# A change to a kernel

A Trainium2 kernel in Tile for eight cores. Each change is traced through the code before it is run; then its result is given, and at the end why.

## The reference

~~~python
import jax, jax.numpy as jnp
from jax import lax
import numpy as np
D_MODEL = 1024
BATCH = 1
SEQ = 2048
DEPTH = 1
HEAD_DIM = 64
CONV_HEADS = 6
CONV_DIM = CONV_HEADS * HEAD_DIM
FOURIER_HEADS = 4
FOURIER_DIM = FOURIER_HEADS * HEAD_DIM
POOL_WINDOWS = (2, 4, 8, 16)
POOL_GROUPS = len(POOL_WINDOWS)
POOL_GROUP_DIM = 96
POOL_DIM = POOL_GROUPS * POOL_GROUP_DIM
MIX_DIM = CONV_DIM + FOURIER_DIM + POOL_DIM
IN_PROJ_DIM = 3 * CONV_DIM + FOURIER_DIM + POOL_DIM
CONV_WIDTH = 3
D_FF = ((8 * D_MODEL // 3 + 255) // 256) * 256
EPS = 1e-6
kernel_name = "hybrid_conv_fourier_pool_encoder"
def rmsnorm(x, g):
    xf = x.astype(jnp.float32)
    y = xf * lax.rsqrt(jnp.mean(xf * xf, axis=-1, keepdims=True) + EPS)
    return (y * g.astype(jnp.float32)).astype(x.dtype)
def short_gated_conv(b_gate, c_gate, h, w_conv):
    u = c_gate * h
    up = jnp.pad(u, ((0, 0), (1, 1), (0, 0)))
    s = u.shape[1]
    conv = (w_conv[0] * up[:, 0:s] + w_conv[1] * up[:, 1:s + 1] + w_conv[2] * up[:, 2:s + 2])
    return b_gate * conv
def fourier_mix(u, w_f):
    b, s, _ = u.shape
    uh = u.astype(jnp.float32).reshape(b, s, FOURIER_HEADS, HEAD_DIM)
    f = jnp.real(jnp.fft.fft2(uh, axes=(1, 3), norm="ortho")).astype(u.dtype)
    y = jnp.einsum("bshd,hde->bshe", f, w_f)
    return y.reshape(b, s, FOURIER_DIM)
def multiscale_pool(u, w_p, scale):
    b, s, _ = u.shape
    ug = u.reshape(b, s, POOL_GROUPS, POOL_GROUP_DIM)
    uf = ug.astype(jnp.float32)
    cs = jnp.concatenate([jnp.zeros((b, 1, POOL_GROUPS, POOL_GROUP_DIM), jnp.float32),
                          jnp.cumsum(uf, axis=1)], axis=1)
    t = jnp.arange(s)
    outs = []
    for g, w in enumerate(POOL_WINDOWS):
        lo = jnp.clip(t - w // 2, 0, s)
        hi = jnp.clip(t + w // 2, 0, s)
        cnt = (hi - lo).astype(jnp.float32)[None, :, None]
        mean = (cs[:, hi, g] - cs[:, lo, g]) / cnt
        outs.append(mean - uf[:, :, g])
    pooled = jnp.stack(outs, axis=2).astype(u.dtype)
    y = jnp.einsum("bsgd,gde->bsge", pooled, w_p).reshape(b, s, POOL_DIM)
    return y * scale
def swiglu(x, w1, w3, w2):
    return (jax.nn.silu(x @ w1) * (x @ w3)) @ w2
def setup_float32(seed: int = 0) -> dict:
    key = jax.random.key(0)
    ks = jax.random.split(key, 16)
    f32 = jnp.float32
    nrm = lambda k, shape, fan: jax.random.normal(k, shape, f32) * (fan ** -0.5)
    return {
        "x": jax.random.normal(ks[0], (BATCH, SEQ, D_MODEL), f32),
        "g_mix": 1.0 + 0.02 * jax.random.normal(ks[1], (DEPTH, D_MODEL), f32),
        "w_in": nrm(ks[2], (DEPTH, D_MODEL, IN_PROJ_DIM), D_MODEL),
        "w_conv": nrm(ks[3], (DEPTH, CONV_WIDTH, CONV_DIM), CONV_WIDTH),
        "w_fourier": nrm(ks[4], (DEPTH, FOURIER_HEADS, HEAD_DIM, HEAD_DIM), HEAD_DIM),
        "w_pool": nrm(ks[5], (DEPTH, POOL_GROUPS, POOL_GROUP_DIM, POOL_GROUP_DIM), POOL_GROUP_DIM),
        "pool_scale": 1.0 + 0.02 * jax.random.normal(ks[6], (DEPTH, POOL_DIM), f32),
        "w_out": nrm(ks[7], (DEPTH, MIX_DIM, D_MODEL), MIX_DIM),
        "g_ffn": 1.0 + 0.02 * jax.random.normal(ks[8], (DEPTH, D_MODEL), f32),
        "w1": nrm(ks[9], (DEPTH, D_MODEL, D_FF), D_MODEL),
        "w3": nrm(ks[10], (DEPTH, D_MODEL, D_FF), D_MODEL),
        "w2": nrm(ks[11], (DEPTH, D_FF, D_MODEL), D_FF),
        "g_final": 1.0 + 0.02 * jax.random.normal(ks[12], (D_MODEL,), f32),
    }
def reference_float32(x, g_mix, w_in, w_conv, w_fourier, w_pool, pool_scale, w_out,
              g_ffn, w1, w3, w2, g_final):
    c0 = CONV_DIM
    for l in range(DEPTH):
        xn = rmsnorm(x, g_mix[l])
        z = xn @ w_in[l]
        b_gate = z[..., 0:c0]
        c_gate = z[..., c0:2 * c0]
        h = z[..., 2 * c0:3 * c0]
        u_f = z[..., 3 * c0:3 * c0 + FOURIER_DIM]
        u_p = z[..., 3 * c0 + FOURIER_DIM:]
        y_a = short_gated_conv(b_gate, c_gate, h, w_conv[l])
        y_b = fourier_mix(u_f, w_fourier[l])
        y_c = multiscale_pool(u_p, w_pool[l], pool_scale[l])
        y = jnp.concatenate([y_a, y_b, y_c], axis=-1)
        x = x + y @ w_out[l]
        x = x + swiglu(rmsnorm(x, g_ffn[l]), w1[l], w3[l], w2[l])
    return rmsnorm(x, g_final)
_drawn_inputs = setup_float32
def setup_float32(seed=0):
    import zlib
    import numpy as np
    out = dict(_drawn_inputs(seed))
    spreads = {}
    factors = {'g_mix': 2.682, 'pool_scale': 19.852, 'g_ffn': 20.891, 'g_final': 24.031}
    for name, (base, spread) in spreads.items():
        noise = np.random.default_rng([zlib.crc32(name.encode()), seed]).standard_normal(out[name].shape)
        drawn = base * np.exp(spread * noise) if base else spread * noise
        out[name] = __import__('jax').numpy.asarray(drawn.astype(out[name].dtype))
    for name, factor in factors.items():
        out[name] = (out[name] * factor).astype(out[name].dtype)
    return out
def setup_inputs():
    return {k: jnp.asarray(v).astype(jnp.bfloat16) for k, v in setup_float32(0).items()}
def reference(**inputs):
    out = reference_float32(**{k: v.astype(jnp.float32) for k, v in inputs.items()})
    return jax.tree.map(lambda v: v.astype(jnp.bfloat16), out)
~~~

## The kernel

This version passes the check below. Lines that stand in the diff are not repeated here, as marked.

~~~python
import numpy as np
import ml_dtypes
import concourse.bass as bass
import concourse.tile as tile
from concourse import mybir
from concourse.replica_groups import get_cc_xor_peer_info
BF = mybir.dt.bfloat16
F32 = mybir.dt.float32
AF = mybir.ActivationFunctionType
ALU = mybir.AluOpType
S, D, FF = 2048, 1024, 2816
NCORE = 8
# ... lines 13 to 32 stand in the diff
    cs = np.zeros((128, 256), np.float32)
    for h in range(2):
# ... lines 35 to 73 stand in the diff
    out = outs[0][0]
    pid = nc.partition_id()
    groups = [list(range(NCORE))]
    mm = nc.tensor.matmul
    V, A, G = nc.vector, nc.scalar, nc.gpsimd
    def after(inst, dep, sync=True):
        cls = mybir.DependencyClass.Sync if sync else mybir.DependencyClass.NoSync
        tc.add_manual_dep(
            inst.ins, dep.ins.name, mybir.DependencyInfo(cls, mybir.DependencyReason.DATA), reason="order"
        )
    with (
        tc.sbuf_pool(name="keep", bufs=1) as keep,
        tc.sbuf_pool(name="wff", bufs=1) as wff,
        tc.psum_pool(name="ps", bufs=8) as pp,
        tc.manual_schedule(engines={mybir.EngineType.PE, mybir.EngineType.SP}),
# ... lines 89 to 263 stand in the diff
            csb = s1.tile([128, 258], F32, name="csb", bufs=3)
# ... lines 265 to 278 stand in the diff
            t0 = s1.tile([128, 256], F32, name="t0", bufs=3)
            V.tensor_tensor(u[:], csbs[c][:], b[:, 0:258], ALU.mult)
            A.activation(t0[:], u[:, 0:256], AF.Copy, scale=prm[:, 16 + c : 17 + c])
# ... lines 282 to 402 stand in the diff
        fins, off = [], 0
        for i, (r0, n) in enumerate(chunks):
            w = D * n // 128
            fins.append(wff.tile([128, 7, w], BF, name=f"fin{i}", offset=off))
            off += 7 * w * 2
        gcm = tc.collective(replica_groups=groups, shared_outs=[f[:] for f in fins], sems=len(chunks))
        cc = gcm.__enter__()
        cc.wait_entry_barrier(synchronizes=[f[:] for f in fins])
        outv = out.rearrange("(r q) n -> r q n", r=8)
        def gather(i, src):
            r0, n = chunks[i]
            h = 128 // n
            w = D // h
            dst, sem = fins[i], cc.sems[i]
            last = i == len(chunks) - 1
            engs = [mybir.EngineType.Pool, mybir.EngineType.SP] + ([mybir.EngineType.Activation] if last else [])
            for arm in tc.SwitchCoreId(engs):
                rank = arm.logical % 8
                base = arm.logical - rank
                peer = [get_cc_xor_peer_info(base + r, r, node_id_4=arm.node_id_4) for r in range(8)]
                if rank:
                    cc.remote_dma(
                        dst[:, rank - 1, :],
                        src,
                        remote_sem=sem,
                        pid=peer[rank].peer_pid,
                        routing_id=peer[rank].peer_routing_id,
                        dma_engine_mask=peer[rank].peer_dma_mask,
                    )
                else:
                    nc.sync.dma_start(out[r0 : r0 + n, :].rearrange("q (j c) -> j q c", j=h), src)
                    total = sum(bin(p.peer_dma_mask).count("1") for p in peer[1:])
                    cc.wait_inc(sem, total, acquire=[dst[:]])
                    for j in range(h):
                        eng = A if last and j % 2 else nc.sync
                        eng.dma_start(
                            outv[1:8, r0 : r0 + n, w * j : w * j + w].rearrange("r q n -> q r n"),
                            dst[n * j : n * j + n],
                        )
        def finish(i, b):
            h = 128 // chunks[i][1]
            w = D // h
            c0 = 16 + 2 * i
            pc = bank()
            mm(pc[:, 0:1], comb[:, (h - 2) * 64 : (h - 2) * 64 + 128], st[:, c0 : c0 + 1], start=True, stop=True)
            A.activation(st[:, c0 + 1 : c0 + 2], pc[:, 0:1], AF.Sqrt, bias=epst[:])
            ob = s2.tile([128, w], BF, name=f"ob{i}")
            V.reciprocal(st[:, 26 + i : 27 + i], st[:, c0 + 1 : c0 + 2])
            V.scalar_tensor_tensor(ob[:], b[:, 0:w], st[:, 26 + i : 27 + i], gfin[h][:], ALU.mult, ALU.mult)
            gather(i, ob[:])
        prev = None
# ... lines 454 to 460 stand in the diff
                    mm(
                        b[n * j : n * j + n, 0:w],
# ... lines 463 to 474 stand in the diff
        gcm.__exit__(None, None, None)
        s2cm.__exit__(None, None, None)
~~~

## The check

Each version is built for the chip and then run in the instruction-level simulator with its race detector on. The run must end, and the outputs must be finite and agree with the reference within bounds. A version can fail by a data race, a semaphore race, a deadlock, NaN or inf, wrong values, a read of memory that it has not written, or a refusal by the build. The simulator fills memory that was never written with NaN and refuses most reads of bytes that still belong to an earlier tile. Tile gives a tile its slot at its first write; tiles of one tag take their slots in the order in which the code first writes them, while other ready work may be reordered; a deadlock over slots is found when the kernel is built.

## Change 1, to the kernel above

~~~diff
--- before.py
+++ after.py
@@ -13,20 +13,22 @@
 ROWS = S // NCORE
 EPS = 1e-6
 WINS = (2, 4, 8, 16)
-HALO = 8
-BAND = 136
 def input_shard_spec():
     return {}
 def _tables():
     bf = ml_dtypes.bfloat16
+    dft = np.zeros((NCORE, 128, 3072), np.float32)
     s = np.arange(1024)
-    dft = np.zeros((NCORE, 128, 8, 512), np.float32)
     for r in range(NCORE):
-        for par in range(2):
-            k = 256 * r + 2 * np.arange(128) + par
-            ph = 2 * np.pi * ((s[:, None] * k[None, :]) % S) / S
+        for cls in (0, 2):
+            k = 256 * r + 4 * np.arange(64) + cls
+            ph = 2 * np.pi * ((s[:512, None] * k[None, :]) % S) / S
             m = np.concatenate([np.cos(ph), np.sin(ph)], 1)
-            dft[r, :, :, 256 * par : 256 * par + 256] = m.reshape(8, 128, 256).transpose(1, 0, 2)
+            dft[r, :, 256 * cls : 256 * cls + 512] = m.reshape(4, 128, 128).transpose(1, 0, 2).reshape(128, 512)
+        k = 256 * r + 2 * np.arange(128) + 1
+        ph = 2 * np.pi * ((s[:, None] * k[None, :]) % S) / S
+        m = np.concatenate([np.cos(ph), np.sin(ph)], 1)
+        dft[r, :, 1024:] = m.reshape(8, 128, 256).transpose(1, 0, 2).reshape(128, 2048)
     c = np.arange(64)
     th = 2 * np.pi * ((c[:, None] * c[None, :]) % 64) / 64
     nrm = 1.0 / np.sqrt(S * 64.0)
@@ -35,39 +37,35 @@
         cs[64 * h : 64 * h + 64, 64 * h : 64 * h + 64] = np.cos(th) * nrm
         cs[64 * h : 64 * h + 64, 128 + 64 * h : 128 + 64 * h + 64] = -np.sin(th) * nrm
     small = np.concatenate([np.eye(128, dtype=np.float32), cs], 1)
-    band = np.zeros((NCORE, 128, 4, 2, BAND), np.float32)
-    bandh = np.zeros((NCORE, 16, 1032), np.float32)
-    bandh[:, :, 1024] = 1.0
-    bandh[0, :8, 1024] = 0.0
-    bandh[7, 8:, 1024] = 0.0
+    ptab = np.zeros((NCORE, 128, 56), np.float32)
+    ch = np.arange(384).reshape(3, 128).T
+    win = np.array(WINS)[ch // 96]
     for r in range(NCORE):
-        for g, w in enumerate(WINS):
-            full = np.zeros((272, 256), np.float32)
-            for t in range(256):
-                T = 256 * r + t
-                lo, hi = max(T - w // 2, 0), min(T + w // 2, S)
-                for q in range(lo, hi):
-                    full[q - 256 * r + 8, t] = 1.0 / (hi - lo)
-                full[t + 8, t] -= 1.0
-            band[r, :, g, 0] = full[8:136, 0:BAND]
-            band[r, :, g, 1] = full[136:264, 256 - BAND :]
-            bandh[r, 0:8, 256 * g : 256 * g + 256] = full[0:8]
-            bandh[r, 8:16, 256 * g : 256 * g + 256] = full[264:272]
+        for side in range(2):
+            for e in range(8):
+                T = 256 * r + 248 * side + e
+                cnt = np.minimum(T + win // 2, S) - np.maximum(T - win // 2, 0)
+                ptab[r, :, side * 8 + e : 48 : 16] = win / cnt
+        for j in range(3):
+            for i in range(2):
+                w = WINS[j + i]
+                ptab[r, :, 48 + 2 * j + i] = np.where(win[:, j] == w, 1.0 / w, 0.0)
+        ptab[r, :, 54] = 1.0
+    ptab[0, :8, 54] = 0.0
+    ptab[7, 8:16, 54] = 0.0
     return (
-        dft.reshape(NCORE * 128, 4096).astype(bf),
+        dft.reshape(NCORE * 128, 3072).astype(bf),
         small.astype(bf),
         np.concatenate([np.tile(np.eye(n, dtype=np.float32), (128 // n, 128 // n)) for n in (64, 32)], 1),
-        band.reshape(NCORE * 128, 8 * BAND).astype(bf),
-        bandh.reshape(NCORE * 16, 1032).astype(bf),
+        ptab.reshape(NCORE * 128, 56),
     )
 def kernel(tc: tile.TileContext, ins: dict, outs: list) -> None:
     nc = tc.nc
-    dft_np, small_np, comb_np, band_np, bandh_np = _tables()
+    dft_np, small_np, comb_np, ptab_np = _tables()
     dft_d = nc.inline_tensor(dft_np, name="dft_tab")
     small_d = nc.inline_tensor(small_np, name="small_tab")
     comb_d = nc.inline_tensor(comb_np, name="comb_tab")
-    band_d = nc.inline_tensor(band_np, name="band_tab")
-    bandh_d = nc.inline_tensor(bandh_np, name="bandh_tab")
+    ptab_d = nc.inline_tensor(ptab_np, name="pool_tab")
     x = ins["x"][0]
     w_in, w_out = ins["w_in"][0], ins["w_out"][0]
     w1, w3, w2 = ins["w1"][0], ins["w3"][0], ins["w2"][0]
@@ -89,175 +87,207 @@
     ):
         def bank(name="bank"):
             return pp.tile([128, 512], F32, name=name, tag="bank")
-        x1b = keep.tile([128, 2, D], BF, name="x1b")
-        xnT2 = keep.tile([128, 8, ROWS], BF, name="xnT2")
+        x1T = keep.tile([128, 8, ROWS], BF, name="x1T")
+        xg = keep.tile([128, 8, ROWS], BF, name="xg")
+        rb2 = keep.tile([128, ROWS], F32, name="rb2")
         ident = keep.tile([128, 128], BF, name="ident")
         comb = keep.tile([128, 256], F32, name="comb")
-        epst = keep.tile([128, 1], F32, name="epst")
         prm = keep.tile([128, 32], F32, name="prm")
         gfin = {h: keep.tile([128, D // h], BF, name=f"gfin{h}") for h in (2, 4)}
         st = keep.tile([128, 40], F32, name="st")
         neghalf = keep.tile([128, 1], F32, name="neghalf")
-        diag = keep.tile([128, 2, 128], BF, name="diag")
-        def rstd(dst, ss, n=128):
-            V.tensor_scalar(ss, ss, EPS, None, ALU.add)
-            G.tensor_tensor(dst, ss, neghalf[:n, :], ALU.pow)
+        epst = keep.tile([128, 1], F32, name="epst")
+        onesb = keep.tile([128, 128], BF, name="onesb")
         s1cm = tc.sbuf_pool(name="stage1", bufs=1)
         s1 = s1cm.__enter__()
         warm = s1.tile([128, 512], BF, name="warm", tag="wb1")
         V.memset(warm[:], 0.0)
         V.memset(neghalf[:], -0.5)
         V.memset(epst[:], EPS)
+        A.activation(st[:, 38:39], neghalf[:], AF.Square)
         ones = s1.tile([128, 128], F32, name="ones")
         V.memset(ones[:], 1.0)
+        V.memset(onesb[:], 1.0)
         xs = s1.tile([128, 2, D], BF, name="xs")
         xh = s1.tile([16, D], BF, name="xh")
         prow = s1.tile([8, 128], BF, name="prow")
-        prow2 = s1.tile([17, 128], BF, name="prow2")
-        pscr = s1.tile([4, 96], BF, name="pscr")
-        bandh = s1.tile([16, 1032], BF, name="bandh")
-        A.dma_start(ident[:], small_d[:, 0:128])
-        A.dma_start(prow[:], ins["g_mix"].rearrange("o (k p) -> (o k) p", p=128))
+        prow2 = s1.tile([20, 128], BF, name="prow2")
+        ptab = s1.tile([128, 56], F32, name="ptab")
+        wf = s1.tile([128, 8, 256], BF, name="wf", tag="wf")
+        wp = s1.tile([128, 8, 384], BF, name="wp")
+        wbt = [s1.tile([128, 8, 384], BF, name=f"wb{i}", tag=f"wb{i}") for i in range(3)]
+        wpbd = s1.tile([128, 3, 384], BF, name="wpbd")
+        wfb = s1.tile([128, 2, 128], BF, name="wfb")
+        cs = s1.tile([128, 256], BF, name="cs")
+        w_in_v = w_in.rearrange("(k p) n -> p k n", p=128)
+        A.dma_start(wf[:, 0:4, :], w_in_v[:, 0:4, 1152:1408])
+        G.dma_start(ident[:], small_d[:, 0:128])
+        G.dma_start(prow[:], ins["g_mix"].rearrange("o (k p) -> (o k) p", p=128))
         for t in range(2):
             nc.sync.dma_start(xs[:, t, :], x[bass.ds(pid * ROWS + 128 * t, 128), :])
         A.dma_start(xh[0:8, :], x[bass.ds(((pid + 7) % 8) * ROWS + 248, 8), :])
         A.dma_start(xh[8:16, :], x[bass.ds(((pid + 1) % 8) * ROWS, 8), :])
-        A.dma_start(bandh[:], bandh_d[bass.ds(pid * 16, 16), :])
-        wf = s1.tile([128, 8, 256], BF, name="wf", tag="wf")
-        wp = s1.tile([128, 8, 384], BF, name="wp")
-        wbt = [s1.tile([128, 8, 384], BF, name=f"wb{i}", tag=f"wb{i}") for i in range(3)]
-        w_in_v = w_in.rearrange("(k p) n -> p k n", p=128)
-        nc.sync.dma_start(wf[:], w_in_v[:, :, 1152:1408])
-        nc.sync.dma_start(wp[:], w_in_v[:, :, 1408:1792])
-        band = s1.tile([128, 4, 2, BAND], BF, name="band")
-        nc.sync.dma_start(
-            band[:], band_d[bass.ds(pid * 128, 128), :].rearrange("p (g a b) -> p g a b", g=4, a=2)
-        )
+        nc.sync.dma_start(wf[:, 4:8, :], w_in_v[:, 4:8, 1152:1408])
+        for q in range(2):
+            nc.sync.dma_start(wp[:, 4 * q : 4 * q + 4, :], w_in_v[:, 4 * q : 4 * q + 4, 1408:1792])
+        A.dma_start(ptab[:], ptab_d[bass.ds(pid * 128, 128), :])
         nc.sync.dma_start(wbt[1][:], w_in_v[:, :, 384:768])
-        wpl = s1.tile([96, 4, 96], BF, name="wpl")
-        nc.sync.dma_start(wpl[:], ins["w_pool"][0].rearrange("g d e -> d g e"))
+        G.memset(wpbd[:], 0.0)
+        G.memset(wfb[:], 0.0)
+        wpv = ins["w_pool"][0]
+        for g in range(4):
+            a = 96 * g
+            while a < 96 * g + 96:
+                e = min(96 * g + 96, (a // 128 + 1) * 128)
+                i = a // 128
+                G.dma_start(
+                    wpbd[a - 128 * i : e - 128 * i, i, 96 * g : 96 * g + 96], wpv[g, a - 96 * g : e - 96 * g, :]
+                )
+                a = e
         nc.sync.dma_start(prow2[0:8, :], ins["g_ffn"].rearrange("o (k p) -> (o k) p", p=128))
         nc.sync.dma_start(prow2[8:17, :], ins["w_conv"][0].rearrange("w (k p) -> (w k) p", p=128))
-        nc.sync.dma_start(pscr[:], ins["pool_scale"].rearrange("o (k p) -> (o k) p", p=96))
+        nc.sync.dma_start(prow2[17:20, :], ins["pool_scale"].rearrange("o (k p) -> (o k) p", p=128))
         nc.sync.dma_start(wbt[2][:], w_in_v[:, :, 768:1152])
-        wfb = s1.tile([128, 2, 128], BF, name="wfb")
-        G.memset(wfb[:], 0.0)
-        wfv = ins["w_fourier"][0].rearrange("(c h) d e -> h d c e", h=2)
-        for h in range(2):
-            nc.sync.dma_start(wfb[64 * h : 64 * h + 64, :, 64 * h : 64 * h + 64], wfv[h])
-        nc.sync.dma_start(wbt[0][:], w_in_v[:, :, 0:384])
-        cs = s1.tile([128, 256], BF, name="cs")
-        nc.sync.dma_start(cs[:], small_d[:, 128:384])
-        nc.sync.dma_start(comb[:], comb_d[:, :])
         wb_ = bank()
         for i in range(8):
             mm(wb_[:], warm[:, 0:128], warm[:], start=True, stop=True)
         pt = bank()
         mm(pt[:, 0:8], prow[:], ident[0:8, 0:8], start=True, stop=True)
         V.tensor_copy(prm[:, 0:8], pt[:, 0:8])
+        xT = s1.tile([128, 8, ROWS], BF, name="xT")
         xnT = s1.tile([128, 8, 272], BF, name="xnT")
-        xhT = s1.tile([128, 8, 16], BF, name="xhT")
-        junk = s1.tile([128, D], BF, name="junk")
+        junk = s1.tile([128, D], BF, name="junk", tag="M")
         dg = s1.tile([128, 2, 128], F32, name="dg")
         dgh = s1.tile([16, 16], F32, name="dgh")
+        def rstd(dst, ss, n=128):
+            V.tensor_scalar(ss, ss, EPS, None, ALU.add)
+            G.tensor_tensor(dst, ss, neghalf[:n, :], ALU.pow)
+        tb = []
+        for t in range(2):
+            for q in range(2):
+                b = bank()
+                tb.append(b)
+                for i in range(4):
+                    k = 4 * q + i
+                    mm(b[:, 128 * i : 128 * i + 128], xs[:, t, 128 * k : 128 * k + 128], ident[:], start=True, stop=True)
+                if (t, q) == (0, 1):
+                    for i in range(4):
+                        A.activation(
+                            xnT[:, 4 + i, 8:136], b[:, 128 * i : 128 * i + 128], AF.Copy, scale=prm[:, 4 + i : 5 + i]
+                        )
+                else:
+                    V.tensor_tensor(
+                        xnT[:, 4 * q : 4 * q + 4, 8 + 128 * t : 136 + 128 * t],
+                        b[:].rearrange("p (k n) -> p k n", n=128),
+                        prm[:, 4 * q : 4 * q + 4].unsqueeze(2).to_broadcast([128, 4, 128]),
+                        ALU.mult,
+                    )
         for t in range(2):
             A.activation(junk[:], xs[:, t, :], AF.Square, scale=1.0 / 32, accum_out=st[:, t : t + 1])
             rstd(st[:, 4 + t : 5 + t], st[:, t : t + 1])
+        A.activation(junk[0:16, :], xh[:], AF.Square, scale=1.0 / 32, accum_out=st[0:16, 2:3])
+        rstd(st[0:16, 6:7], st[0:16, 2:3], 16)
+        V.tensor_scalar(st[0:16, 7:8], st[0:16, 6:7], ptab[0:16, 54:55], None, ALU.mult)
+        V.tensor_scalar(dgh[:], ident[0:16, 0:16], st[0:16, 7:8], None, ALU.mult)
+        for t in range(2):
             V.tensor_scalar(dg[:, t, :], ident[:], st[:, 4 + t : 5 + t], None, ALU.mult)
             for q in range(2):
-                b = bank()
-                for i in range(4):
-                    k = 4 * q + i
-                    mm(b[:, 128 * i : 128 * i + 128], xs[:, t, 128 * k : 128 * k + 128], ident[:], start=True, stop=True)
-                V.tensor_tensor(
-                    xnT[:, 4 * q : 4 * q + 4, 8 + 128 * t : 136 + 128 * t],
-                    b[:].rearrange("p (k n) -> p k n", n=128),
-                    prm[:, 4 * q : 4 * q + 4].unsqueeze(2).to_broadcast([128, 4, 128]),
-                    ALU.mult,
+                V.tensor_copy(
+                    xT[:, 4 * q : 4 * q + 4, 128 * t : 128 * t + 128], tb[2 * t + q][:].rearrange("p (k n) -> p k n", n=128)
                 )
-        A.activation(junk[0:16, :], xh[:], AF.Square, scale=1.0 / 32, accum_out=st[0:16, 2:3])
-        rstd(st[0:16, 6:7], st[0:16, 2:3], 16)
-        V.tensor_scalar(st[0:16, 7:8], st[0:16, 6:7], bandh[:, 1024:1025], None, ALU.mult)
-        V.tensor_scalar(dgh[:], ident[0:16, 0:16], st[0:16, 7:8], None, ALU.mult)
-        b = bank()
+        U = s1.tile([128, 2, 256], BF, name="U")
+        every = s1.tile([128, 8, 512], BF, name="every", tag="every")
+        hb, ub0, ub1 = bank(), bank(), bank()
+        ub = (ub0, ub1)
+        for t in range(2):
+            for k in range(8):
+                mm(ub[t][:, 0:256], xnT[:, k, 8 + 128 * t : 136 + 128 * t], wf[:, k, :], start=k == 0, stop=k == 7)
+            U_i = V.tensor_scalar(U[:, t, :], ub[t][:, 0:256], st[:, 4 + t : 5 + t], None, ALU.mult)
         for k in range(8):
-            mm(b[:, 16 * k : 16 * k + 16], xh[:, 128 * k : 128 * k + 128], ident[0:16, 0:16], start=True, stop=True)
-        V.tensor_tensor(
-            xhT[:],
-            b[:, 0:128].rearrange("p (k n) -> p k n", n=16),
-            prm[:, 0:8].unsqueeze(2).to_broadcast([128, 8, 16]),
-            ALU.mult,
-        )
-        G.tensor_copy(xnT[:, :, 0:8], xhT[:, :, 0:8])
-        G.tensor_copy(xnT[:, :, 264:272], xhT[:, :, 8:16])
-        U = s1.tile([128, 2, 256], BF, name="U")
-        every = s1.tile([128, 8, 512], BF, name="every")
-        for t in range(2):
-            b = bank()
-            for k in range(8):
-                mm(b[:, 0:256], xnT[:, k, 8 + 128 * t : 136 + 128 * t], wf[:, k, :], start=k == 0, stop=k == 7)
-            V.tensor_scalar(U[:, t, :], b[:, 0:256], st[:, 4 + t : 5 + t], None, ALU.mult)
+            mm(hb[:, 16 * k : 16 * k + 16], xh[:, 128 * k : 128 * k + 128], ident[0:16, 0:16], start=True, stop=True)
+        for side in range(2):
+            V.tensor_tensor(
+                xnT[:, :, 264 * side : 264 * side + 8],
+                hb[:, 0:128].rearrange("p (k n) -> p k n", n=16)[:, :, 8 * side : 8 * side + 8],
+                prm[:, 0:8].unsqueeze(2).to_broadcast([128, 8, 8]),
+                ALU.mult,
+            )
         with tc.collective(replica_groups=groups, shared_outs=[every[:]], sems=1) as cc:
             cc.remote_dma_broadcast_einops(
                 every[:], U[:].rearrange("p a b -> p (a b)"), remote_sem=cc.sems[0], repeat="R p f -> S p R f"
             )
             cc.wait_inc(cc.sems[0], 16, acquire=[every[:]])
+        def proj(w, c, lo, n):
+            b = bank()
+            for k in range(8):
+                mm(b[:, 0:n], w[:, k, 128 * c : 128 * c + 128], xnT[:, k, lo : lo + n], start=k == 0, stop=k == 7)
+            return b
+        pb = [proj(wp, c, 0, 272) for c in range(3)]
         rb = s1.tile([128, 2, 272], F32, name="rb")
         b = bank()
-        mm(b[:, 256:272], ones[0:16, :], dgh[:], start=True, stop=True)
         for t in range(2):
             mm(b[:, 128 * t : 128 * t + 128], ones[:], dg[:, t, :], start=True, stop=True)
+        mm(b[:, 256:272], ones[0:16, :], dgh[:], start=True, stop=True)
         A.copy(rb[:, 0, 8:264], b[:, 0:256])
         A.copy(rb[:, 0, 0:8], b[:, 256:264])
         A.copy(rb[:, 0, 264:272], b[:, 264:272])
         A.activation(rb[:, 1, :], rb[:, 0, :], AF.Square)
-        upr = s1.tile([128, 2, 384], BF, name="upr")
-        uph = s1.tile([16, 384], BF, name="uph")
-        for t in range(2):
-            b = bank()
-            for k in range(8):
-                mm(b[:, 0:384], xnT[:, k, 8 + 128 * t : 136 + 128 * t], wp[:, k, :], start=k == 0, stop=k == 7)
-            hold = A.activation(upr[:, t, :], b[:, 0:384], AF.Copy, scale=st[:, 4 + t : 5 + t])
-        b = bank()
-        for k in range(8):
-            mm(b[0:16, 0:384], xhT[:, k, :], wp[:, k, :], start=k == 0, stop=k == 7)
-        A.activation(uph[:], b[0:16, 0:384], AF.Copy, scale=st[0:16, 7:8])
-        dft = s1.tile([128, 8, 512], BF, name="dft")
-        d = nc.sync.dma_start(dft[:], dft_d[bass.ds(pid * 128, 128), :].rearrange("p (k n) -> p k n", n=512))
-        after(d, hold)
-        wo = s1.tile([128, 5, D], BF, name="wo")
-        wop = s1.tile([96, 4, D], BF, name="wop")
-        nc.sync.dma_start(wo[:], w_out[0:640, :].rearrange("(k p) n -> p k n", p=128))
-        nc.sync.dma_start(wop[:], w_out[640:1024, :].rearrange("(k p) n -> p k n", p=96))
+        upT = s1.tile([128, 3, 272], F32, name="upT")
+        for c in range(3):
+            V.tensor_tensor(upT[:, c, :], pb[c][:, 0:272], rb[:, 0, :], ALU.mult)
+        S2 = s1.tile([128, 3, 272], F32, name="S2")
+        S4 = s1.tile([128, 3, 272], F32, name="S4")
+        S8 = s1.tile([128, 2, 272], F32, name="S8")
+        S16 = s1.tile([128, 272], F32, name="S16")
+        M = s1.tile([128, 3, ROWS], F32, name="M", tag="M")
+        poolT = s1.tile([128, 3, ROWS], BF, name="poolT")
+        V.tensor_tensor(S2[:, :, 1:272], upT[:, :, 0:271], upT[:, :, 1:272], ALU.add)
+        V.tensor_tensor(S4[:, :, 2:271], S2[:, :, 1:270], S2[:, :, 3:272], ALU.add)
+        V.tensor_tensor(S8[:, :, 4:269], S4[:, 1:3, 2:267], S4[:, 1:3, 6:271], ALU.add)
+        G.tensor_tensor(S16[:, 8:264], S8[:, 1, 4:260], S8[:, 1, 12:268], ALU.add)
+        mid = slice(8, 264)
+        for j, (lo, hi) in enumerate(
+            ((S2[:, 0, mid], S4[:, 0, mid]), (S4[:, 1, mid], S8[:, 0, mid]), (S8[:, 1, mid], S16[:, mid]))
+        ):
+            A.activation(M[:, j, :], lo, AF.Copy, scale=ptab[:, 48 + 2 * j : 49 + 2 * j])
+            V.scalar_tensor_tensor(M[:, j, :], hi, ptab[:, 49 + 2 * j : 50 + 2 * j], M[:, j, :], ALU.mult, ALU.add)
+        for side in range(2):
+            V.tensor_tensor(
+                M[:, :, 248 * side : 248 * side + 8],
+                M[:, :, 248 * side : 248 * side + 8],
+                ptab[:, 0:48].rearrange("p (j s e) -> p j s e", s=2, e=8)[:, :, side, :],
+                ALU.mult,
+            )
+        V.tensor_tensor(poolT[:], M[:], upT[:, :, mid], ALU.subtract)
+        wfv = ins["w_fourier"][0].rearrange("(c h) d e -> h d c e", h=2)
+        d = nc.sync.dma_start(wbt[0][:], w_in_v[:, :, 0:384])
+        after(d, U_i)
+        for h in range(2):
+            nc.sync.dma_start(wfb[64 * h : 64 * h + 64, :, 64 * h : 64 * h + 64], wfv[h])
+        nc.sync.dma_start(cs[:], small_d[:, 128:384])
+        wo = s1.tile([128, 8, D], BF, name="wo")
+        wov = w_out.rearrange("(k p) n -> p k n", p=128)
+        nc.sync.dma_start(wo[:, 0:3, :], wov[:, 0:3, :])
+        dft = s1.tile([128, 3072], BF, name="dft")
+        nc.sync.dma_start(dft[:], dft_d[bass.ds(pid * 128, 128), :])
+        nc.sync.dma_start(wo[:, 5:8, :], wov[:, 5:8, :])
+        nc.sync.dma_start(wo[:, 3:5, :], wov[:, 3:5, :])
         w1t, w3t = [], []
         w1v = w1.rearrange("(k p) n -> p k n", p=128)
         w3v = w3.rearrange("(k p) n -> p k n", p=128)
-        for j in range(11):
-            a = wff.tile([128, 8, 256], BF, name=f"w1_{j}", offset=8192 * j)
-            c = wff.tile([128, 8, 256], BF, name=f"w3_{j}", offset=8192 * j + 4096)
-            nc.sync.dma_start(a[:], w1v[:, :, 256 * j : 256 * j + 256])
-            nc.sync.dma_start(c[:], w3v[:, :, 256 * j : 256 * j + 256])
-            w1t.append(a)
-            w3t.append(c)
+        def load13(pool, j, **kw):
+            for nm, v, l in (("w1", w1v, w1t), ("w3", w3v, w3t)):
+                a = pool.tile([128, 8, 256], BF, name=f"{nm}_{j}", **{k: v0 + 4096 * (nm == "w3") for k, v0 in kw.items()})
+                nc.sync.dma_start(a[:], v[:, :, 256 * j : 256 * j + 256])
+                l.append(a)
+        for j in range(9):
+            load13(wff, j, offset=8192 * j)
+        nc.sync.dma_start(comb[:], comb_d[:, :])
         for h, gt in gfin.items():
             n, w = 128 // h, D // h
             for i in range(h):
                 nc.sync.dma_start(gt[n * i : n * i + n, :], ins["g_final"][w * i : w * i + w].partition_broadcast(n))
-        poolT = s1.tile([96, 4, ROWS], BF, name="poolT")
-        yc = s1.tile([96, 4, ROWS], BF, name="yc")
-        for g in range(4):
-            b = bank()
-            sl = slice(96 * g, 96 * g + 96)
-            mm(b[0:96, 0:BAND], upr[:, 0, sl], band[:, g, 0, :], start=True, stop=False, skip_group_check=True)
-            mm(b[0:96, 256 - BAND : 256], upr[:, 1, sl], band[:, g, 1, :], start=False, stop=False, skip_group_check=True)
-            mm(b[0:96, 0:256], uph[:, sl], bandh[:, 256 * g : 256 * g + 256], start=False, stop=True, skip_group_check=True)
-            A.copy(poolT[:, g, :], b[0:96, 0:256])
         ya = s1.tile([128, 3, ROWS], BF, name="ya")
-        def proj(w, c, lo, n):
-            b = bank()
-            for k in range(8):
-                mm(b[:, 0:n], w[:, k, 128 * c : 128 * c + 128], xnT[:, k, lo : lo + n], start=k == 0, stop=k == 7)
-            return b
         csbs, t0s = [], []
         for c in range(3):
             b = proj(wbt[1], c, 7, 258)
@@ -265,14 +295,8 @@
             V.tensor_tensor(csb[:], b[:, 0:258], rb[:, 1, 7:265], ALU.mult)
             csbs.append(csb)
         pt = bank()
-        mm(pt[:, 0:17], prow2[:], ident[0:17, 0:17], start=True, stop=True)
-        mm(pt[0:96, 32:36], pscr[:], ident[0:4, 0:4], start=True, stop=True)
-        V.tensor_copy(prm[:, 8:25], pt[:, 0:17])
-        V.tensor_copy(prm[0:96, 25:29], pt[0:96, 32:36])
-        for g in range(4):
-            b = bank()
-            mm(b[0:96, 0:256], wpl[:, g, :], poolT[:, g, :], start=True, stop=True)
-            A.activation(yc[:, g, :], b[0:96, 0:256], AF.Copy, scale=prm[0:96, 25 + g : 26 + g])
+        mm(pt[:, 0:20], prow2[:], ident[0:20, 0:20], start=True, stop=True)
+        V.tensor_copy(prm[:, 8:28], pt[:, 0:20])
         for c in range(3):
             b = proj(wbt[2], c, 7, 258)
             u = s1.tile([128, 258], F32, name="u", bufs=2)
@@ -282,121 +306,135 @@
             V.scalar_tensor_tensor(t0[:], u[:, 1:257], prm[:, 19 + c : 20 + c], t0[:], ALU.mult, ALU.add)
             V.scalar_tensor_tensor(t0[:], u[:, 2:258], prm[:, 22 + c : 23 + c], t0[:], ALU.mult, ALU.add)
             t0s.append(t0)
-        Mcs = s1.tile([128, 2, 2, 128], BF, name="Mcs")
-        for c in range(2):
-            b = bank()
-            for i in range(2):
-                mm(b[:, 128 * i : 128 * i + 128], cs[:, 128 * i : 128 * i + 128], wfb[:, c, :], start=True, stop=True)
-            A.copy(Mcs[:, c, :, :], b[:, 0:256].rearrange("p (i n) -> p i n", n=128))
         for c in range(3):
             b = proj(wbt[0], c, 8, 256)
             V.tensor_tensor(t0s[c][:], t0s[c][:], rb[:, 0, 8:264], ALU.mult)
             V.tensor_tensor(ya[:, c, :], t0s[c][:], b[:, 0:256], ALU.mult)
+        Mcs = s1.tile([128, 2, 2, 128], BF, name="Mcs")
+        for c in range(2):
+            b = bank()
+            for i in range(2):
+                mm(b[:, 128 * i : 128 * i + 128], cs[:, 128 * i : 128 * i + 128], wfb[:, c, :], start=True, stop=True)
+            A.copy(Mcs[:, c, :, :], b[:, 0:256].rearrange("p (i n) -> p i n", n=128))
+        yc = s1.tile([128, 3, ROWS], BF, name="yc")
+        for jo in range(3):
+            b = bank()
+            src = [ji for ji in range(3) if abs(ji - jo) < 2]
+            for ji in src:
+                mm(b[:, 0:256], wpbd[:, ji, 128 * jo : 128 * jo + 128], poolT[:, ji, :], start=ji == src[0], stop=ji == src[-1])
+            A.activation(yc[:, jo, :], b[:, 0:256], AF.Copy, scale=prm[:, 25 + jo : 26 + jo])
+        yb = s1.tile([128, 2, ROWS], BF, name="yb")
+        yk = [ya[:, c, :] for c in range(3)] + [yb[:, c, :] for c in range(2)] + [yc[:, c, :] for c in range(3)]
+        ob_ = [bank() for _ in range(4)]
+        def oproj(d, ks, first=False, last=False):
+            for k in ks:
+                mm(
+                    ob_[d // 2][:, 256 * (d % 2) : 256 * (d % 2) + 256],
+                    wo[:, k, 128 * d : 128 * d + 128],
+                    yk[k],
+                    start=first and k == ks[0],
+                    stop=last and k == ks[-1],
+                    skip_group_check=True,
+                )
         Up = s1.tile([128, 4, 512], BF, name="Up", tag="wf")
         Um = s1.tile([128, 4, 512], BF, name="Um", tag="wb1")
-        for i in range(2):
-            sl = slice(2 * i, 2 * i + 2)
-            V.tensor_tensor(Up[:, sl], every[:, 2 * i : 2 * i + 2, :], every[:, 4 + 2 * i : 6 + 2 * i, :], ALU.add)
-        for i in range(2):
-            sl = slice(2 * i, 2 * i + 2)
-            V.tensor_tensor(Um[:, sl], every[:, 2 * i : 2 * i + 2, :], every[:, 4 + 2 * i : 6 + 2 * i, :], ALU.subtract)
-        yb = s1.tile([128, 2, ROWS], BF, name="yb")
-        PQ = [s1.tile([128, 2, 128, 2], BF, name=f"PQ{c}") for c in range(2)]
-        for par, src in enumerate((Up, Um)):
-            for c in range(2):
-                b = bank()
-                for kt in range(8):
+        Ue = s1.tile([128, 2, 2, 512], BF, name="Ue", tag="wb2")
+        V.tensor_tensor(Um[:, 0:2], every[:, 0:2, :], every[:, 4:6, :], ALU.subtract)
+        V.tensor_tensor(Um[:, 2:4], every[:, 2:4, :], every[:, 6:8, :], ALU.subtract)
+        V.tensor_tensor(Up[:, 0:2], every[:, 0:2, :], every[:, 4:6, :], ALU.add)
+        V.tensor_tensor(Up[:, 2:4], every[:, 2:4, :], every[:, 6:8, :], ALU.add)
+        V.tensor_tensor(Ue[:, 0], Up[:, 0:2], Up[:, 2:4], ALU.add)
+        V.tensor_tensor(Ue[:, 1], Up[:, 0:2], Up[:, 2:4], ALU.subtract)
+        for d in range(8):
+            oproj(d, (0, 1, 2), first=True)
+        PQ = [s1.tile([128, 2, 64, 4], BF, name=f"PQ{c}") for c in range(2)]
+        for c in range(2):
+            b = bank()
+            for kt in range(8):
+                o = (kt % 2) * 256 + 128 * c
+                mm(
+                    b[:, 256:512],
+                    Um[:, kt // 2, o : o + 128],
+                    dft[:, 1024 + 256 * kt : 1280 + 256 * kt],
+                    start=kt == 0,
+                    stop=kt == 7,
+                )
+            for h in range(2):
+                for kt in range(4):
                     o = (kt % 2) * 256 + 128 * c
                     mm(
-                        b[:, 0:256],
-                        src[:, kt // 2, o : o + 128],
-                        dft[:, kt, 256 * par : 256 * par + 256],
+                        b[:, 128 * h : 128 * h + 128],
+                        Ue[:, h, kt // 2, o : o + 128],
+                        dft[:, 512 * h + 128 * kt : 512 * h + 128 * kt + 128],
                         start=kt == 0,
-                        stop=kt == 7,
+                        stop=kt == 3,
                     )
-                A.copy(PQ[c][:, :, :, par], b[:, 0:256].rearrange("p (i n) -> p i n", n=128))
-        def terms(t, n):
-            rs, ns = slice(128 * t, 128 * t + 128), slice(512 * n, 512 * n + 512)
-            r = [(ya[:, c, rs], wo[:, c, ns]) for c in range(3)]
-            r += [(yc[:, g, rs], wop[:, g, ns]) for g in range(4)]
-            return r + [(yb[:, c, rs], wo[:, 3 + c, ns]) for c in range(2)]
-        def run(b, tm, i0, i1):
-            for i in range(i0, i1):
-                mm(b[:], tm[i][0], tm[i][1], start=i == 0, stop=i == len(tm) - 1)
-        def fourier_out():
-            for c in range(2):
-                b = bank()
-                for i in range(2):
-                    mm(b[:, 0:256], Mcs[:, c, i, :], PQ[c][:, i].rearrange("p a b -> p (a b)"), start=i == 0, stop=i == 1)
-                A.copy(yb[:, c, :], b[:, 0:256])
-        def resid(b, t, n):
-            ns = slice(512 * n, 512 * n + 512)
-            V.tensor_tensor(x1b[:, t, ns], b[:], xs[:, t, ns], ALU.add)
-            A.activation(
-                junk[:, 0:512], x1b[:, t, ns], AF.Square, scale=1.0 / 32, accum_out=st[:, 8 + 2 * t + n : 9 + 2 * t + n]
+            A.copy(
+                PQ[c][:].rearrange("p i m (a b) -> p i (m a) b", b=2)[:, :, :, 1],
+                b[:, 256:512].rearrange("p (i n) -> p i n", n=128),
             )
-        def norm2(t):
-            V.tensor_scalar(st[:, 12 + t : 13 + t], st[:, 8 + 2 * t : 9 + 2 * t], st[:, 9 + 2 * t : 10 + 2 * t], EPS, ALU.add, ALU.add)
-            G.tensor_tensor(st[:, 14 + t : 15 + t], st[:, 12 + t : 13 + t], neghalf[:], ALU.pow)
-            V.tensor_scalar(diag[:, t, :], ident[:], st[:, 14 + t : 15 + t], None, ALU.mult)
-        def trans2(t):
-            for q in range(2):
-                b = bank()
-                for i in range(4):
-                    k = 4 * q + i
-                    mm(b[:, 128 * i : 128 * i + 128], x1b[:, t, 128 * k : 128 * k + 128], diag[:, t, :], start=True, stop=True)
-                V.tensor_tensor(
-                    xnT2[:, 4 * q : 4 * q + 4, 128 * t : 128 + 128 * t],
-                    b[:].rearrange("p (k n) -> p k n", n=128),
-                    prm[:, 8 + 4 * q : 12 + 4 * q].unsqueeze(2).to_broadcast([128, 4, 128]),
-                    ALU.mult,
-                )
-        T = {(t, n): terms(t, n) for t in range(2) for n in range(2)}
-        b00, b01 = bank(), bank()
-        run(b00, T[0, 0], 0, 7)
-        fourier_out()
-        run(b01, T[0, 1], 0, 7)
-        run(b00, T[0, 0], 7, 9)
-        resid(b00, 0, 0)
-        run(b01, T[0, 1], 7, 9)
-        resid(b01, 0, 1)
-        norm2(0)
-        b10 = bank()
-        run(b10, T[1, 0], 0, 9)
-        resid(b10, 1, 0)
-        b11 = bank()
-        run(b11, T[1, 1], 0, 5)
-        trans2(0)
-        run(b11, T[1, 1], 5, 9)
-        resid(b11, 1, 1)
-        norm2(1)
+            for h in range(2):
+                A.copy(PQ[c][:, :, :, 2 * h], b[:, 128 * h : 128 * h + 128].rearrange("p (i n) -> p i n", n=64))
+        for d in range(8):
+            oproj(d, (5, 6, 7))
+        for c in range(2):
+            b = bank()
+            for i in range(2):
+                mm(b[:, 0:256], Mcs[:, c, i, :], PQ[c][:, i].rearrange("p a b -> p (a b)"), start=i == 0, stop=i == 1)
+            A.copy(yb[:, c, :], b[:, 0:256])
+        sq = s1.tile([128, 4, 512], BF, name="sq", tag="every")
+        for dp in range(4):
+            for d in (2 * dp, 2 * dp + 1):
+                oproj(d, (3, 4), last=True)
+            dd = slice(2 * dp, 2 * dp + 2)
+            V.tensor_tensor(x1T[:, dd, :], ob_[dp][:].rearrange("p (k n) -> p k n", n=256), xT[:, dd, :], ALU.add)
+            for d in (2 * dp, 2 * dp + 1):
+                A.activation(xg[:, d, :], x1T[:, d, :], AF.Copy, scale=prm[:, 8 + d : 9 + d])
+            x1v = x1T[:, dd, :].rearrange("p k n -> p (k n)")
+            V.tensor_tensor(sq[:, dp, :], x1v, x1v, ALU.mult)
+            if dp % 2:
+                V.tensor_tensor(sq[:, dp, :], sq[:, dp, :], sq[:, dp - 1, :], ALU.add)
+        V.tensor_tensor(sq[:, 1, :], sq[:, 1, :], sq[:, 3, :], ALU.add)
+        def up_mm(f, k, b):
+            j, o = f // 2, 128 * (f % 2)
+            for i, w in enumerate((w1t, w3t)):
+                mm(b[:, 256 * i : 256 * i + 256], w[j][:, k, o : o + 128], xg[:, k, :], start=k == 0, stop=k == 7, skip_group_check=True)
+        NF = 3
+        fb = [bank() for _ in range(NF)]
+        for k in range(8):
+            for f in range(NF):
+                up_mm(f, k, fb[f])
+        b = bank()
+        for h in range(2):
+            mm(b[:, 0:256], onesb[:], sq[:, 1, 256 * h : 256 * h + 256], start=h == 0, stop=h == 1)
+        A.activation(rb2[:], b[:, 0:256], AF.Sqrt, scale=1.0 / D, bias=epst[:])
+        V.reciprocal(rb2[:], rb2[:])
         s1cm.__exit__(None, None, None)
         s2cm = tc.sbuf_pool(name="stage2", bufs=1, reuse_waits="tile")
         s2 = s2cm.__enter__()
         hT = s2.tile([128, 22, ROWS], BF, name="hT")
         w2t = []
+        for j in range(9, 11):
+            load13(s2, j)
         for j in range(11):
             a = s2.tile([128, 2, D], BF, name=f"w2_{j}")
             nc.sync.dma_start(a[:], w2[256 * j : 256 * j + 256, :].rearrange("(k p) n -> p k n", p=128))
             w2t.append(a)
-        def up(f, r0, n):
-            b = bank()
-            j, o = f // 2, 128 * (f % 2)
-            for i, w in enumerate((w1t, w3t)):
-                for k in range(8):
-                    mm(b[:, 256 * i : 256 * i + n], w[j][:, k, o : o + 128], xnT2[:, k, r0 : r0 + n], start=k == 0, stop=k == 7)
+        def up_out(f, b):
+            ab = s2.tile([128, 2, 256], F32, name="ab", bufs=3)
+            V.tensor_tensor(
+                ab[:], b[:].rearrange("p (i n) -> p i n", n=256), rb2[:].unsqueeze(1).to_broadcast([128, 2, 256]), ALU.mult
+            )
             sg = s2.tile([128, 256], F32, name="sg", bufs=3)
-            A.activation(sg[:, 0:n], b[:, 0:n], AF.Silu)
-            V.tensor_tensor(hT[:, f, r0 : r0 + n], sg[:, 0:n], b[:, 256 : 256 + n], ALU.mult)
-        NF = 4
+            A.activation(sg[:], ab[:, 0, :], AF.Silu)
+            V.tensor_tensor(hT[:, f, :], sg[:], ab[:, 1, :], ALU.mult)
         for f in range(NF):
-            up(f, 0, 128)
-        trans2(1)
-        up(NF, 0, 128)
-        for f in range(NF + 1):
-            up(f, 128, 128)
-        for f in range(NF + 1, 22):
-            up(f, 0, 256)
+            up_out(f, fb[f])
+        for f in range(NF, 22):
+            b = bank()
+            for k in range(8):
+                up_mm(f, k, b)
+            up_out(f, b)
         chunks = [(0, 64), (64, 64), (128, 64), (192, 32), (224, 32)]
         A.activation(st[0:1, 36:37], epst[0:1, :], AF.Sqrt)
         junk2 = s2.tile([128, 512], BF, name="junk2")
@@ -454,7 +492,6 @@
         for i, (r0, n) in enumerate(chunks):
             h = 128 // n
             w = D // h
-            t, q0 = r0 // 128, r0 % 128
             b = bank()
             for f in range(22):
                 for j in range(h):
@@ -463,12 +500,23 @@
                         hT[:, f, r0 : r0 + n],
                         w2t[f // 2][:, f % 2, w * j : w * j + w],
                         start=f == 0,
-                        stop=False,
+                        stop=f == 21,
+                        skip_group_check=True,
                     )
+                if f == 1:
+                    kk = 8 // h
+                    for k in range(kk):
+                        for j in range(h):
+                            mm(
+                                b[n * j : n * j + n, 128 * k : 128 * k + 128],
+                                x1T[:, kk * j + k, r0 : r0 + n],
+                                ident[:],
+                                start=False,
+                                stop=False,
+                                skip_group_check=True,
+                            )
                 if f == 4 and prev:
                     finish(*prev)
-            for j in range(h):
-                mm(b[n * j : n * j + n, 0:w], ident[:, q0 : q0 + n], x1b[:, t, w * j : w * j + w], start=False, stop=True)
             A.activation(junk2[:, 0:w], b[:, 0:w], AF.Square, scale=1.0 / 32, accum_out=st[:, 16 + 2 * i : 17 + 2 * i])
             prev = (i, b)
         finish(*prev)
~~~

### Trace

1. Hunks in order.
   - Tables: `dft` becomes 3072 columns split by frequency class; `band`/`bandh` give way to `ptab` (56 fp32 columns).
   - Keep pool: `x1b`, `xnT2`, `diag` go; `x1T`, `xg`, `rb2`, `onesb` come.
   - Stage 1 loads: `wf` is split over two queues, `wpbd` is block-diagonal, and `prow2` has 20 rows. `junk` and `M` share tag "M".
   - Transposes: four banks `tb` feed both `xnT` and `xT`; `hb`, `ub0`, `ub1` follow.
   - Pooling: shifted adds S2 to S16 replace band matmuls.
   - Weights: nine w1/w3 pairs in `wff`, two in stage 2.
   - Fourier: `Ue` on tag "wb2"; one bank per c carries three groups.
   - Output projection: four banks `ob_`, two values of d per bank, in three visits per d.
   - FFN: `up_mm` interleaves w1 and w3 over k in one bank; `up_out` scales by `rb2`.
   - Tail: the residual enters at `f == 1` through `ident`.

2. Tables. Class 0 goes to columns 0:512 and class 2 to 512:1024 (`256 * cls : 256 * cls + 512`); odd frequencies go to 1024:3072. The reader uses `512 * h + 128 * kt` for kt 0..3, last slice 896:1024, and `1024 + 256 * kt`, last slice 2816:3072. For k = 4m a shift of 512 gives phase 1, and for k = 4m+2 it gives -1. That matches `Ue[:, 0]` as a sum and `Ue[:, 1]` as a difference. The layout closes.

3. Pool tables and sums. `ptab[r, :, side * 8 + e : 48 : 16]` names three columns, and the reader views (j s e) as 3, 2, 8, the same strides. S2 is written on 1:272, S4 on 2:271, S8 on 4:269 and S16 on 8:264. S4 reads S2 at 1:270 and 3:272. S8 reads S4 at 2:267 and 6:271. S16 reads S8 at 4:260 and 12:268. Every read lies inside a written range, so no NaN comes from here. S2[t] is u[t-1]+u[t], matching the half-open window, and higher levels keep that alignment. Halo columns of `xnT` are written from `hb` before `proj(wp, c, 0, 272)`.

4. Does any new operand break an engine rule? GpSimd is given `S16`, memsets and `rstd`, all SBUF. The `x1T` add takes one PSUM input, `ob_[dp]`, and SBUF `xT`; `up_out` takes PSUM `b` and SBUF `rb2`. The Trainium skill allows one PSUM tensor input on VectorE. All matmul outputs are at most 512 fp32 columns. Closed.

5. Space in bytes per partition. Stage 1 by groups:
   - inputs, parameter rows and `ptab` 6880; `wf` 4096; `wp` 6144; three wb tags 18432;
   - `ones` 512; `wpbd` 2304; `wfb` and `cs` 1024; `xT` 4096; `xnT` 4352; "M" 3072; `dg`, `dgh`, `U` 2112;
   - `every` 8192; `rb` 2176; upT/S2/S4 9792; S8 and S16 3264; `poolT` 1536; `wo` 16384; `dft` 6144;
   - `ya` 1536; csb/u/t0 8232; `Mcs`, `yc`, `yb`, `PQ` 5632.

   That is about 115912. `wff` is 9·8192 = 73728, and `fins` needs only 28672. The keep pool is about 12.6 thousand. The total is near 202 thousand against about 208 KiB, so about 10 KiB remains. It fits.

6. Slots. `warm` precedes `wbt[1]`, which precedes `Um` on "wb1". `wbt[2]` precedes `Ue` on "wb2", and `wf` precedes `Up`. `every` is read by the Um/Up operations before `sq` takes its slot. `junk` is last used in the norm before `M`. PSUM: warm-up, prm, four `tb`, `ub0` and `ub1` make eight; `hb` takes the freed warm-up bank, which has no reader. Later four `ob_` plus three `fb` plus the rb2 bank make eight, and the Fourier banks are drained before `fb`. No cycle appears.

7. The Fourier bank: the odd group on 256:512 runs all eight kt before h = 0 starts on 0:128, and h = 1 starts after h = 0 ends. A later start clears bits, not data, and no finished group is extended. Closed.

8. `ob_`: do two groups stay open in one bank? For d = 0, `oproj(d, (0, 1, 2), first=True)` writes columns 0:256 of `ob_[0]`, with `start=first and k == ks[0]`, so k = 0 starts and k = 1, 2 add. For d = 1 the same call writes columns 256:512 of the same bank, again with a start at k = 0. The Trainium skill's PSUM page states that a `first_mm` matmul clears the written bits of the whole 2 KiB bank on the quadrants it writes. Both outputs span 128 partitions, so columns 0:256 lose their bits while holding the sum of k = 0, 1, 2.
   Next, `oproj(d, (5, 6, 7))` for d = 0 has `start=False`. At k = 5 the bits are clear, so it overwrites; k = 6, 7, 3, 4 then add. The conv branch `ya` is lost for d = 0, and likewise d = 2, 4, 6. Odd d keep theirs.

9. Could the simulator clear only the written columns? The earlier code relied on the wide rule: its first band matmul started on 0:136 and the second, without start, wrote 120:256. Columns 136:256 had no start of their own, yet had to be overwritten in banks used before (the warm-up matmuls wrote all 512 columns). That version passes, which fits a whole-bank clear. `skip_group_check=True` removes only the group check, not the clear.

10. `up_mm` has the same form in every FFN tile. At k = 0, i = 0 starts on 0:256, then i = 1 starts on 256:512 and clears the bits of 0:256. At k = 1, i = 0 writes without start onto clear bits and overwrites the k = 0 product. From k = 2 to k = 7 it adds. The w1 product thus lacks channels 0..127 of 1024 for all 22 f, while w3 keeps all eight terms. The removed `up` ran all k of one half before starting the other, so it was not exposed.

11. Tail. At f = 0 each j starts at partition n·j with n = 64 or 32, hence in distinct quadrants, and all w columns are set. The identity matmuls at `f == 1` write `128 * k`, kk = 4 or 2 pieces covering w = 512 or 256, and add. `x1T[:, kk * j + k, r0 : r0 + n]` transposed is the right channel block. Sound.

12. Size of the error. Four of eight channel blocks of x1 lose the gated-conv contribution, and the gate argument of every silu loses one eighth of its terms, roughly a third of its standard deviation. With `g_ffn` scaled by about 20.9 the FFN dominates, so the final norm cannot hide it. The lost values are finite and the overwrites are ordered on the PE queue, so neither NaN nor a race arises.

13. Weighing: the build, space, slots and reads close. Two accumulation faults are certain on every schedule. `ob_` is met first, and `up_mm` alone would suffice. The forecast is a complete run with finite, wrong outputs.

Verdict before the run: it gives wrong values (chance of passing: 4 in 100).

### Result

The version gave wrong values.

~~~text
AssertionError: relative error 4.817962e-01 > 2e-2
assert 0.4817962245628555 < 0.02
~~~

## Trying a fix

Steps 8 and 10 found this fault: the second start in one bank, in `ob_` and in `up_mm`, drops earlier terms, hence relative error 0.4817962245628555 against the bound 0.02. The repair has to leave one start per bank, on the first matmul issued there.

~~~diff
--- before.py
+++ after.py
@@ -333,5 +333,5 @@
                     wo[:, k, 128 * d : 128 * d + 128],
                     yk[k],
-                    start=first and k == ks[0],
+                    start=first and d % 2 == 0 and k == ks[0],
                     stop=last and k == ks[-1],
                     skip_group_check=True,
@@ -399,5 +399,5 @@
             j, o = f // 2, 128 * (f % 2)
             for i, w in enumerate((w1t, w3t)):
-                mm(b[:, 256 * i : 256 * i + 256], w[j][:, k, o : o + 128], xg[:, k, :], start=k == 0, stop=k == 7, skip_group_check=True)
+                mm(b[:, 256 * i : 256 * i + 256], w[j][:, k, o : o + 128], xg[:, k, :], start=k == 0 and i == 0, stop=k == 7, skip_group_check=True)
         NF = 3
         fb = [bank() for _ in range(NF)]
~~~

The even d and `i == 0` go first on the ordered PE queue, so their start clears the whole bank. The other half's first matmul then finds clear bits and overwrites, and every later term adds. No tile, slot or wait changes. The pool windows, frequency classes and tail layout recount correctly. What remains is a hidden value fault, or bf16 rounding of `x1T`, `xg` and `sq` against 0.02; both look unlikely. Chance of passing: 92 in 100.

The patched version passed the check.

The pass confirms that one start per bank, issued first, gives right values in `ob_` and in `up_mm`. It does not show the share of either hunk, since neither was tested alone, and the patched version was not run on a chip. The patch cures the fault: it adds no order, moves no tile and keeps all of the change. The printed code shows no further place that needs the same repair. One start per bank is not the only cure, though the try says that the repair has to leave one: groups that run one after the other may each have a start, as the three in the Fourier bank do.

## Why change 1 failed

The deciding rule is on the Trainium skill's PSUM page: the first flag clears written bits, not data, over the whole 2 KiB bank on the quadrants written, and a later matmul without it overwrites where the bit is clear. The removed `up` ran all eight k of one half before starting the other, which protected it. A chip would be harmed too: the page measured this overwrite on trn2, with no error raised.

The trace in hindsight. Steps 8 and 10 decided it and hold; the repair edits the `start` conditions they name. Recounted, with each slot padded to 32 bytes: stage 1 is 116032 bytes and the keep pool 12640; with 73728 for `wff` the total is 202400 of about 208 KiB. Step 9 inferred the simulator's clear width from the old band matmuls on 0:136 and 120:256; the wrong values and the pass of the patched version agree with it. Step 12's size estimate was no calculation of the final error. The pass also shows that the space, slot and table steps hide no failure of this check.

To carry over. When a change interleaves two accumulation groups in one PSUM bank and their outputs touch a common 32-partition quadrant, list the matmuls in issue order and see whether a second start falls before the first group's last matmul. `skip_group_check=True` on such lines calls for that trace by hand.
